# A change to a kernel

A Trainium2 kernel in raw Bass. Each change is traced through the code before it is run; then its result is given, and at the end why.

## The inputs

From the reference program:

~~~python
D_MODEL = 1024
BATCH = 1
SEQ = 1024
DEPTH = 1
FOX_HEAD_DIM = 64
FOX_WIDTH = D_MODEL // 2
FOX_HEADS = FOX_WIDTH // FOX_HEAD_DIM
Q_BLOCK = 128
MLSTM_HEADS = 4
MLSTM_WIDTH = D_MODEL // 2
MLSTM_HEAD_DIM = MLSTM_WIDTH // MLSTM_HEADS
CONV_WIDTH = 4
CHUNK = 128
D_FF = -(-8 * D_MODEL // (3 * 256)) * 256
EPS = 1e-6
IN_SPLIT_SIZES = (
    FOX_WIDTH, FOX_WIDTH, FOX_WIDTH, FOX_HEADS,
    MLSTM_WIDTH, MLSTM_WIDTH, MLSTM_WIDTH, MLSTM_HEADS, MLSTM_HEADS,
    MLSTM_WIDTH,
    D_MODEL, D_MODEL,
)
IN_WIDTH = sum(IN_SPLIT_SIZES)
kernel_name = 'fox_mlstm_gated_hybrid_block'
_drawn_inputs = setup_inputs
def setup_inputs(seed: int = 0) -> dict:
    key = jax.random.key(seed)
    ks = jax.random.split(key, 20)
    def nrm(k, shape, scale):
        return jax.random.normal(k, shape, jnp.float32) * scale
    return {
        'x': nrm(ks[0], (BATCH, SEQ, D_MODEL), 1.0),
        'g_mix': 1.0 + nrm(ks[1], (DEPTH, D_MODEL), 0.02),
        'w_in': nrm(ks[2], (DEPTH, D_MODEL, IN_WIDTH), D_MODEL ** -0.5),
        'b_fox_f': jnp.linspace(1.0, 4.0, FOX_HEADS)[None, :] + nrm(ks[3], (DEPTH, FOX_HEADS), 0.01),
        'g_q_fox': 1.0 + nrm(ks[4], (DEPTH, FOX_HEAD_DIM), 0.02),
        'g_k_fox': 1.0 + nrm(ks[5], (DEPTH, FOX_HEAD_DIM), 0.02),
        'conv_w': nrm(ks[6], (DEPTH, CONV_WIDTH, 2 * MLSTM_WIDTH), CONV_WIDTH ** -0.5),
        'conv_b': nrm(ks[7], (DEPTH, 2 * MLSTM_WIDTH), 0.01),
        'b_mlstm_i': nrm(ks[8], (DEPTH, MLSTM_HEADS), 0.1),
        'b_mlstm_f': jnp.linspace(3.0, 6.0, MLSTM_HEADS)[None, :] + nrm(ks[9], (DEPTH, MLSTM_HEADS), 0.01),
        'g_mlstm_h': 1.0 + nrm(ks[10], (DEPTH, MLSTM_WIDTH), 0.02),
        'w_fox_out': nrm(ks[11], (DEPTH, FOX_WIDTH, D_MODEL), FOX_WIDTH ** -0.5),
        'w_mlstm_out': nrm(ks[12], (DEPTH, MLSTM_WIDTH, D_MODEL), MLSTM_WIDTH ** -0.5),
        'w_o': nrm(ks[13], (DEPTH, D_MODEL, D_MODEL), D_MODEL ** -0.5),
        'g_ffn': 1.0 + nrm(ks[14], (DEPTH, D_MODEL), 0.02),
        'w_gate': nrm(ks[15], (DEPTH, D_MODEL, D_FF), D_MODEL ** -0.5),
        'w_up': nrm(ks[16], (DEPTH, D_MODEL, D_FF), D_MODEL ** -0.5),
        'w_down': nrm(ks[17], (DEPTH, D_FF, D_MODEL), D_FF ** -0.5),
    }
def setup_inputs(seed=0):
    import zlib
    import numpy as np
    out = dict(_drawn_inputs(seed))
    spreads = {}
    factors = {'g_mix': 3.843,
     'g_q_fox': 8.0,
     'g_k_fox': 8.0,
     'conv_b': 64.0,
     'b_mlstm_i': 64.0,
     'g_mlstm_h': 8.0,
     'g_ffn': 4.064}
    for name, (base, spread) in spreads.items():
        noise = np.random.default_rng([zlib.crc32(name.encode()), seed]).standard_normal(out[name].shape)
        drawn = base * np.exp(spread * noise) if base else spread * noise
        out[name] = __import__('jax').numpy.asarray(drawn.astype(out[name].dtype))
    for name, factor in factors.items():
        out[name] = (out[name] * factor).astype(out[name].dtype)
    return out
~~~

## The kernel

This version passes the check below. Parts that the changes do not touch are left out, as marked.

~~~python
from contextlib import ExitStack
import numpy as np
import concourse.bass as bass
from concourse import mybir
F32 = mybir.dt.float32
F32R = mybir.dt.float32r
BF16 = mybir.dt.bfloat16
ACT = mybir.ActivationFunctionType
ALU = mybir.AluOpType
AX_X = mybir.AxisListType.X
P = 128
SEQ = 1024
D_MODEL = 1024
KT = D_MODEL // P
TT = SEQ // P
HALF = SEQ // 2
FOX_HEADS, FOX_DIM = 8, 64
FOX_WIDTH = FOX_HEADS * FOX_DIM
PAIRS = FOX_HEADS // 2
ML_HEADS, ML_DIM = 4, 128
ML_WIDTH = ML_HEADS * ML_DIM
CHUNK = 128
CHUNKS = SEQ // CHUNK
# ... lines 24 to 29 left out
COL = {}
# ... lines 31 to 39 left out
RING = 3
U_GATES = 0
U_VALUES = 1
U_FOX = U_VALUES + 8
FOX_UNITS = 6
U_ML = U_FOX + PAIRS * FOX_UNITS
ML_UNITS = 3
ML_STEPS = CHUNKS // 2
U_MERGE = U_ML + ML_STEPS * ML_UNITS
U_FFN = U_MERGE + 2 * KT
# ... lines 50 to 56 left out
def ml_stores(q, j):
    before = 4 + 2 * PAIRS
    return before + 2 * q + (j == 2) if j % 2 == 0 else before + q
TURN_GAP, VALUES_GAP = 3, 6
ATTEND_AFTER = 12
def fox_schedule():
# ... lines 63 to 65 left out
        steps = half(j, h)
# ... lines 67 to 69 left out
    steps = 2 * TT
# ... lines 71 to 96 left out
        if e[0] == "half" and e[1] in (2, 3) and e[2] == 1:
            later += [(seen + 5 * n, ("conv", e[1], n)) for n in range(TAPS)] + [(seen + 21, ("silu", e[1]))]
# ... lines 99 to 106 stand in the diff
            if h == 0:
                out.append(("unit", j))
# ... lines 109 to 115 left out
    return out + steps
def turn_fill(s, part):
# ... lines 118 to 131 stand in the diff
    return ML_SETUP + ML_V_STEPS * q + ML_OFFSET[kind, c] + steps
def hybrid_block(nc, x, g_mix, w_in, b_fox_f, g_q_fox, g_k_fox, conv_w, conv_b, b_mlstm_i, b_mlstm_f,
                 g_mlstm_h, w_fox_out, w_mlstm_out, w_o, g_ffn, w_gate, w_up, w_down, out):
    fox_steps, ml_steps = fox_schedule(), ml_schedule()
    w_in, conv_w, w_fox_out, w_mlstm_out, w_o = w_in[0], conv_w[0], w_fox_out[0], w_mlstm_out[0], w_o[0]
    w_gate, w_up, w_down = w_gate[0], w_up[0], w_down[0]
    d_qk = nc.dram_tensor("d_qk", (2 * ML_HEADS, P, SEQ), F32, kind="Internal").ap()
    d_v = nc.dram_tensor("d_v", (TT, P, ML_WIDTH), F32, kind="Internal").ap()
    d_ob = nc.dram_tensor("d_ob", (ML_HEADS, P, SEQ), F32, kind="Internal").ap()
    d_g = nc.dram_tensor("d_g", (2 * KT, P, SEQ), F32, kind="Internal").ap()
    d_c = nc.dram_tensor("d_c", (2, FOX_HEADS, SEQ), F32, kind="Internal").ap()
    d_m = nc.dram_tensor("d_m", (2, ML_HEADS, SEQ), F32, kind="Internal").ap()
# ... lines 144 to 147 left out
    with ExitStack() as ctx:
        def sb(name, shape, dt=F32, where=ctx):
            return where.enter_context(nc.sbuf_tensor(name, shape, dt))
        def sem(name):
            return ctx.enter_context(nc.semaphore(name))
        actT_hi = sb("actT_hi", [P, KT, SEQ], F32R)
        actT_lo = sb("actT_lo", [P, KT, SEQ], F32R)
        W_hi = sb("W_hi", [P, RING, 1024], F32R)
        W_lo = sb("W_lo", [P, RING, 1024], F32R)
        W_raw = sb("W_raw", [P, RING, 1024])
        ident = sb("ident", [P, P])
# ... lines 159 to 164 left out
        g_ml = sb("g_ml", [P, ML_HEADS])
# ... lines 166 to 169 left out
        uT = sb("uT", [P, CHUNKS, ML_HEADS])
        emT = sb("emT", [P, CHUNKS, ML_HEADS])
        nmax = sb("nmax", [P, 2])
# ... lines 173 to 178 stand in the diff
            dump0 = sb("dump0", [P, 4, D_MODEL], where=early)
        with ExitStack() as gates:
            V = sb("V", [P, TT, FOX_WIDTH], where=gates)
            z = sb("z", [GATE_ROWS, SEQ], where=gates)
# ... lines 183 to 185 left out
            csum = sb("csum", [GATE_ROWS, SEQ], where=gates)
            negs = sb("negs", [GATE_ROWS, SEQ], where=gates)
            u_m = sb("u_m", [GATE_ROWS, 2, SEQ], where=gates)
            shift = sb("shift", [GATE_ROWS, SEQ], where=gates)
# ... lines 190 to 206 stand in the diff
            dump = sb("dump", [P, 4, D_MODEL], where=late)
        big = ctx.enter_context(nc.sbuf_tensor("big_region", [P, 2 * TT * D_MODEL], F32))
        with ExitStack() as fox:
# ... lines 210 to 235 stand in the diff
            return PS[:, bank:bank + 2, :].rearrange("p b n -> p (b n)")[:, 0:(s // 2 + 1) * P]
# ... lines 237 to 241 left out
        cols_set = sem("cols_set")
# ... lines 243 to 247 left out
        w_lo = sem("w_lo")
# ... lines 249 to 252 left out
        turned = sem("turned")
        act_hi = sem("act_hi")
        act_lo = sem("act_lo")
# ... lines 256 to 263 left out
        tile_mm = sem("tile_mm")
        tile_out = sem("tile_out")
# ... lines 266 to 281 left out
        tanh_set = sem("tanh_set")
# ... lines 283 to 297 stand in the diff
        mix_v = sem("mix_v")
# ... lines 299 to 308 left out
        def w_tile(parts, slot):
            return parts[:, slot, :].rearrange("p (k n) -> p k n", k=KT)
        def hi_lo(product, hi_a, lo_a, hi_b, lo_b, first, last):
            product(hi_a, hi_b, first, False)
            product(hi_a, lo_b, False, False)
            return product(lo_a, hi_b, False, last)
        block = ctx.enter_context(nc.Block())
        @block.tensor
        def _(pe):
            def product(dst):
                return lambda a, b, start, stop: pe.matmul(dst, a, b, start=start, stop=stop)
# ... lines 320 to 385 left out
            with pe.Fori(0, PAIRS) as p:
                for step in fox_steps:
# ... lines 388 to 439 left out
                    elif kind == "values":
# ... lines 441 to 447 left out
                        for b in range(i + 1):
                            head = bass.ds(p * P + hd * FOX_DIM, FOX_DIM)
                            last = pe.matmul(PS[:, 7, 0:FOX_DIM], probT[:, b, :], V[:, b, head],
# ... lines 451 to 453 left out
            with pe.Fori(0, ML_STEPS) as q:
                for step in ml_steps:
                    kind, *at = step
                    if kind == "unit":
                        j, = at
                        pe.wait_ge(w_lo, U_ML + ML_UNITS * q + j + 1)
                    elif kind == "dense":
                        j, h, a, b = at
                        done = 2 * FOX_UNITS * PAIRS + 2 * ML_UNITS * q + 2 * j + h
                        if a == 0:
                            pe.wait_ge(tile_out, done + 1)
                        last = dense(h, j % RING, h, a, b)
                        if b == 24:
# ... lines 467 to 478 stand in the diff
                        c, = at
                        pe.wait_ge(chunk_in[2][c], 16 * (q + 1))
# ... lines 481 to 487 stand in the diff
                        c, = at
# ... lines 489 to 509 stand in the diff
                    pe.wait_ge(x_add, X_START + 16 * tile + g - 3)
                    tok, cols = slice(t * P, (t + 1) * P), slice(c * 512, (c + 1) * 512)
                    last = hi_lo(product(PS[:, 4 + g % 4, :]), A_hi[:, a_slot, tok], A_lo[:, a_slot, tok],
                                 W_hi[:, slot, cols], W_lo[:, slot, cols], True, True)
                    last.then_inc(down_mm, 1)
# ... lines 515 to 541 stand in the diff
                for i in range(3):
                    n = U_MERGE + 2 * i + 1
                    branches(3 * r + i + 1, n + 6 * r, n % RING, n + 6 * r + 1, (n + 1) % RING, i)
            n = U_MERGE + 13
# ... lines 546 to 586 left out
        def _(act):
            def split(n, rounds=0):
                slot = n % RING
                act.wait_ge(w_raw[slot], 16 * raw_count(n, rounds))
                act.activation(W_hi[:, slot, :], W_raw[:, slot, :], ACT.Copy).then_inc(w_hi, 1)
            def squares(round_, tiles, arrived, src, dst):
                for t in tiles:
                    arrived(t)
                    if t >= 4:
                        act.wait_ge(sumsq, TT * round_ + t - 3)
                    act.activation(dst[:, t % 4, :], src[:, t, :], ACT.Square,
                                   accum_out=stat[:, 0, t:t + 1]).then_inc(sumsq, 1)
                    if t % 4 == 3:
                        act.wait_ge(sumsq, TT * round_ + t + 1)
                        act.activation(stat[:, 1, t - 3:t + 1], stat[:, 0, t - 3:t + 1], ACT.Sqrt,
# ... lines 602 to 608 stand in the diff
            act.activation(stat[:, 1, 0:1], eps_col[:], ACT.Sqrt).then_inc(table_in, 1)
# ... lines 610 to 612 left out
            act.activation(W_hi[:, 0, :], W_raw[:, 0, :], ACT.Copy).then_inc(w_hi, 1)
# ... lines 614 to 705 left out
            with act.Fori(0, ML_STEPS) as q:
                for step in ml_steps:
# ... lines 708 to 712 left out
                    elif kind == "half":
# ... lines 714 to 718 left out
                        act.activation(stage[:, j % 2, h * HALF:(h + 1) * HALF], PS[:, h, :], ACT.Tanh,
                                       scale=0.5).then_inc(tile_out, 1)
                    elif kind == "kq":
                        c, = at
                        act.wait_ge(ml_v, ml_at(q, "kq", c, 2))
                        act.activation(decay[:], decay[:], ACT.Exp).then_inc(decay_set, 1)
                    elif kind == "out":
                        c, = at
# ... lines 727 to 748 stand in the diff
                for i in range(3):
                    m = 3 * r + i + 1
                    act.wait_ge(down_mm, DOWN_START + 16 * (m - 1))
                    split(U_MERGE + 2 * i + 3, 2 * r)
                    merge_hi(m, (i + 1) % 3, 0)
                    act.wait_ge(br_mm, 4 * (m + 1))
# ... lines 755 to 803 left out
        def _(dve):
            def split(n, rounds=0):
                slot = n % RING
                dve.wait_ge(w_hi, n + RING * rounds + 1)
                dve.tensor_tensor(W_lo[:, slot, :], W_raw[:, slot, :], W_hi[:, slot, :].bitcast(F32),
                                  ALU.subtract).then_inc(w_lo, 1)
# ... lines 810 to 816 left out
            def norm_lo(round_, h, tiles):
                for k in tiles:
                    tokens = slice(h * HALF, (h + 1) * HALF)
# ... lines 820 to 834 left out
            dve.tensor_tensor(W_lo[:, 0, :], W_raw[:, 0, :], W_hi[:, 0, :].bitcast(F32),
                              ALU.subtract).then_inc(w_lo, 1)
            norm_lo(0, 0, range(KT))
            norm_lo(0, 1, range(KT))
# ... lines 839 to 844 stand in the diff
                dve.wait_ge(gate_mm, h + 1)
                dve.tensor_scalar(z[:, h * HALF:(h + 1) * HALF], PS[0:GATE_ROWS, h, :], gate_bias[:], None,
                                  ALU.add).then_inc(gate_v, 1)
# ... lines 848 to 889 left out
            with dve.Fori(0, PAIRS) as p:
                for step in fox_steps:
                    kind, *at = step
                    if kind == "unit":
                        j, = at
                        split(U_FOX + j + 2, FOX_UNITS // RING * p)
                    elif kind == "half":
                        j, h = at
                        n = 2 * FOX_UNITS * p + 2 * j + h
# ... lines 899 to 906 stand in the diff
                        tap = TAPS - 1 - n
                        if n == 0:
                            dve.wait_ge(tile_out, 2 * FOX_UNITS * p + 2 * j + 4)
                            dve.tensor_scalar(conv_acc[:], conv_in[:, tap:tap + SEQ], taps[:, tile, tap].opt(),
                                              taps[:, tile, TAPS].opt(), ALU.mult, ALU.add).then_inc(conv_step, 1)
# ... lines 912 to 916 left out
                    elif kind == "norm":
                        x_, h = at
                        tokens = slice(h * HALF, (h + 1) * HALF)
                        dst = (QA, KA)[x_]
# ... lines 921 to 955 left out
                    elif kind == "values":
                        s, = at
                        i, hd = divmod(s, 2)
                        n = 2 * TT * p + s
                        dve.wait_ge(rinv_set, n + 1)
# ... lines 961 to 967 stand in the diff
                    kind, *at = step
                    if kind == "unit":
                        j, = at
                        split(U_ML + j + 2, ML_UNITS // RING * q)
# ... lines 972 to 982 left out
                    chunk = bass.ds(2 * q + c, 1)
                    def step_done(n, kind=kind, c=c):
                        dve.wait_ge(ml_v, ml_at(q, kind, c, n))
                    def by_head(cols):
# ... lines 987 to 993 stand in the diff
                        u_cols = uT[:, chunk, :].rearrange("p a h -> p (a h)")
# ... lines 995 to 1001 stand in the diff
                                          ALU.mult).then_inc(ml_v, 1)
                        dve.tensor_tensor(kw[:], PS[:, 6, :].rearrange("p (h t) -> p h t", h=ML_HEADS),
                                          by_head(decay[:, :, CHUNK - 1]), ALU.mult).then_inc(ml_v, 1)
                    elif kind == "num":
# ... lines 1006 to 1020 left out
                        for b in range(2):
                            two = PS[:, 3 + b, 0:258].rearrange("p (h n) -> p h n", h=2)
                            dve.tensor_tensor(hb[:, 2 * b:2 * b + 2, :], two[:, :, 0:ML_DIM],
                                              hstat[:, 1, 2 * b:2 * b + 2].unsqueeze(2).to_broadcast([P, 2, ML_DIM]),
                                              ALU.mult).then_inc(ml_v, 1)
                    elif kind == "state":
# ... lines 1027 to 1033 stand in the diff
                        step_done(7, "num")
                        dve.tensor_reduce(hstat[:, 2, :], hb[:], AX_X, ALU.add).then_inc(ml_v, 1)
                        step_done(1)
                        dve.tensor_scalar(hstat[:, 2, :], hstat[:, 2, :], -1.0 / ML_DIM, None,
                                          ALU.mult).then_inc(ml_v, 1)
                        step_done(2)
                        dve.tensor_tensor(hb[:], hb[:], by_head(hstat[:, 2, :]), ALU.add).then_inc(ml_v, 1)
                        step_done(3)
                        dve.tensor_tensor(hsq[:], hb[:], hb[:], ALU.mult).then_inc(ml_v, 1)
                        step_done(4)
                        dve.tensor_reduce(hstat[:, 3, :], hsq[:], AX_X, ALU.add).then_inc(ml_v, 1)
# ... lines 1045 to 1067 stand in the diff
                    cols = slice(c * 512, (c + 1) * 512)
                    dve.wait_ge(x_add, X_START + 16 * (tile - 1) + g + 1)
                    dve.wait_ge(down_mm, DOWN_START + 16 * tile + g + 1)
                    dve.tensor_tensor(X[:, t, cols], X[:, t, cols], PS[:, 4 + g % 4, :],
                                      ALU.add).then_inc(x_add, 1)
            def a_lo_part(tile, h, a_slot, src):
                tokens = slice(h * HALF, (h + 1) * HALF)
# ... lines 1075 to 1077 left out
            def mix_fox(m):
                dve.wait_ge(g_in[0], 16 * (m + 1))
                for h in range(2):
                    tokens = slice(h * HALF, (h + 1) * HALF)
                    dve.wait_ge(br_mm, 4 * m + h + 1)
                    dve.tensor_tensor(sg[:, 0, tokens], PS[:, h, :], sg[:, 0, tokens], ALU.mult).then_inc(mix_v, 1)
            def mix_ml(m, h):
                tokens = slice(h * HALF, (h + 1) * HALF)
# ... lines 1086 to 1090 left out
            def merge_tile(m, n, rounds, a_slot):
# ... lines 1092 to 1096 left out
                a_lo_part(m, 0, a_slot, 0)
                add_down(m - 1, range(10, 16))
                mix_ml(m, 1)
# ... lines 1100 to 1106 stand in the diff
            for t in range(TT):
                dve.wait_ge(x_in[t], 32)
            with dve.Fori(0, 2) as r:
# ... lines 1110 to 1120 left out
            def glu_gate(m, h):
                tokens = slice(h * HALF, (h + 1) * HALF)
# ... lines 1123 to 1158 left out
        def _(sp):
# ... lines 1160 to 1171 left out
            for b, name in enumerate(("va", "vb")):
                for u in range(4):
# ... lines 1174 to 1176 left out
                    src = w_in[2 * u * P:2 * (u + 1) * P, COL[name]:COL[name] + 512]
# ... lines 1178 to 1186 left out
            def load_branches(n, slot, m):
# ... lines 1188 to 1191 left out
                sp.dma_start(raw[:, 4:8, :], w_cols(w_mlstm_out, P * m)).then_inc(w_raw[slot], 16)
            def load_rows(n, slot, w, tile):
                sp.wait_ge(w_lo, n - 2)
                sp.dma_start(W_raw[:, slot, :],
                             w.rearrange("(k p) n -> k p n", p=P)[bass.ds(tile, 1)].rearrange("a p n -> (a p) n"))\
# ... lines 1197 to 1206 stand in the diff
                    load_branches(n, (2 * i + 3) % RING, 3 * r + i + 2)
                    load_rows(n + 1, (2 * i + 4) % RING, w_o, 3 * r + i + 1)
            load_rows(U_MERGE + 15, 15 % RING, w_o, KT - 1)
            load(U_FFN, U_FFN % RING, w_cols(w_gate, 0))
            load(U_FFN + 1, (U_FFN + 1) % RING, w_cols(w_up, 0))
            with sp.Fori(0, FT // 2 - 1) as r:
                for i in range(2):
                    n = U_FFN + 6 * r + 3 * i + 2
                    slot = U_FFN + 3 * i + 2
# ... lines 1216 to 1229 left out
        def _(pool):
            def wait(signal, count):
                pool.wait_ge(signal, count)
                pool.sem_inc(transfer_due, 1)
# ... lines 1234 to 1265 left out
            for dst, src in ((d_c[0], csum[0:FOX_HEADS, :]), (d_c[1], negs[0:FOX_HEADS, :]),
                             (d_m[0], negs[rows, :]), (d_m[1], wi_em[rows, 0, :])):
                pool.dma_start(dst, src).then_inc(rows_out, 16)
            for t in range(TT):
                pool.wait_ge(val_out, TT + t + 1)
                pool.dma_start(d_v[t], stage[:, t % 2, 0:ML_WIDTH]).then_inc(stored[t % 2], 16)
            def store(dst, slot):
                pool.dma_start(dst, stage[:, slot, :]).then_inc(stored[slot], 16)
            def one(d, at):
# ... lines 1275 to 1303 stand in the diff
                    if kind == "half" and at[1] == 1:
                        j = at[0]
                        wait(tile_set, 4 * PAIRS + ML_UNITS * q + j + 1)
                        store(one(d_g, G_IN_FOX + ML_UNITS * q + j), j % 2)
                    elif kind == "out" and more:
# ... lines 1309 to 1328 stand in the diff
_INS = ["x", "g_mix", "w_in", "b_fox_f", "g_q_fox", "g_k_fox", "conv_w", "conv_b", "b_mlstm_i", "b_mlstm_f",
        "g_mlstm_h", "w_fox_out", "w_mlstm_out", "w_o", "g_ffn", "w_gate", "w_up", "w_down"]
# ... lines 1331 to 1343 left out
~~~

## The check

Each version is built for the chip and then run in the instruction-level simulator with its race detector on. The run must end, and the outputs must be finite and agree with the reference within bounds. A version can fail by a data race, a semaphore race, a deadlock, NaN or inf, wrong values, a read of memory that it has not written, or a refusal by the build. The simulator fills memory that was never written with NaN and refuses most reads of bytes that still belong to an earlier tile.

## Change 1, to the kernel above

~~~diff
--- before.py
+++ after.py
@@ -99,8 +99,9 @@
     assert not later
     return head + out + [x for a in attend[used:] for x in a]
 def ml_schedule():
-    steps = [("kq", 0), ("num", 0), ("state", 0), ("kq", 1), ("out", 0), ("num", 1), ("state", 1), ("out", 1)]
-    at = [0, 18, 36, 62, 66, 86, 106, 143]
+    steps = [("kq", 0), ("num", 0), ("state", 0), ("kq", 1), ("out", 0), ("num", 1), ("flip", 0), ("state", 1),
+             ("out", 1), ("flip", 1)]
+    at = [0, 18, 34, 54, 58, 74, 84, 90, 104, 138]
     out, seen = [], 0
     for j in range(ML_UNITS):
         for h in (0, 1):
@@ -118,14 +119,15 @@
     i = s // 2
     return (s if i < 4 else 8 + 2 * (s - 8)) + part
 FILLS = turn_fill(2 * TT - 1, 1) + 1
-ML_STEP_COUNT = {"kq": 5, "num": 7, "state": 4, "out": 7}
-ML_SETUP = 2
+ML_STEP_COUNT = {"kq": 5, "num": 7, "state": 4, "out": 7, "flip": 1}
+ML_SETUP = 3
 ML_OFFSET = {}
 ML_V_STEPS = 0
 for _step in ml_schedule():
     if _step[0] in ML_STEP_COUNT:
         ML_OFFSET[_step] = ML_V_STEPS
         ML_V_STEPS += ML_STEP_COUNT[_step[0]]
+Y_BANKS = (4, 5, 7, 6, 2, 3, 4, 5)
 X_START = 16
 DOWN_START = 16
 def ml_at(q, kind, c, steps):
@@ -173,6 +175,11 @@
         psumrow = sb("psumrow", [P, 2])
         rinv = sb("rinv", [P, 2])
         hstat = sb("hstat", [P, 6, ML_HEADS])
+        def chunk_buffers(n, where):
+            return (sb(f"qc{n}", [P, ML_HEADS, CHUNK], where=where), sb(f"kc{n}", [P, ML_HEADS, CHUNK], where=where),
+                    sb(f"vc{n}", [P, ML_HEADS, ML_DIM + 1], where=where),
+                    sb(f"m_rows{n}", [P, 2, ML_HEADS, CHUNK], where=where),
+                    sb(f"oc{n}", [P, ML_HEADS, CHUNK], where=where))
         with ExitStack() as early:
             X0 = sb("X0", [P, TT, D_MODEL], where=early)
             scale0 = sb("scale0", [P, TT, P], where=early)
@@ -190,17 +197,15 @@
             wi_em = sb("wi_em", [GATE_ROWS, 2, SEQ], where=gates)
             m_prev = sb("m_prev", [GATE_ROWS, CHUNKS], where=gates)
         with ExitStack() as mid:
-            V_ = sb("V_", [P, TT, FOX_WIDTH], where=mid)
+            sb("fox_V", [P, TT, FOX_WIDTH], where=mid)
             QA = sb("QA", [FOX_DIM + 2, 2, SEQ], where=mid)
             KA = sb("KA", [FOX_DIM + 2, 2, SEQ], where=mid)
             Y = sb("Y", [P, TT, FOX_WIDTH], where=mid)
-            HN = sb("HN", [P, CHUNKS, ML_WIDTH], where=mid)
+            YB = sb("YB", [P, ML_HEADS, SEQ], where=mid)
         with ExitStack() as mlp:
-            qc = sb("qc", [P, 2, ML_HEADS, CHUNK], where=mlp)
-            kc = sb("kc", [P, 2, ML_HEADS, CHUNK], where=mlp)
-            vc = sb("vc", [P, 2, ML_HEADS, ML_DIM + 1], where=mlp)
-            m_rows = sb("m_rows", [P, 2, 2, ML_HEADS, CHUNK], where=mlp)
+            chunk1 = chunk_buffers(1, mlp)
             state = sb("state", [P, ML_HEADS, ML_DIM + 1], where=mlp)
+            HN = sb("HN", [P, ML_WIDTH], where=mlp)
         with ExitStack() as late:
             X = sb("X", [P, TT, D_MODEL], where=late)
             scale = sb("scale", [P, TT, P], where=late)
@@ -210,26 +215,26 @@
             stage = sb("stage", [P, 2, SEQ], where=fox)
             sq = sb("sq", [P, HALF], where=fox)
             root = sb("root", [P, HALF], where=fox)
-            qk_raw = sb("qk_raw", [P, 2, SEQ], where=fox)
             prob = sb("prob", [P, 2, SEQ], where=fox)
             probT = sb("probT", [P, TT, P], where=fox)
+            qk_raw = sb("qk_raw", [P, 2, SEQ], where=fox)
             conv_in = sb("conv_in", [P, TAPS - 1 + SEQ], where=fox)
             conv_acc = sb("conv_acc", [P, SEQ], where=fox)
         with ExitStack() as mlt:
-            stage_ = sb("stage_", [P, 2, SEQ], where=mlt)
+            sb("ml_stage_", [P, 2, SEQ], where=mlt)
             decay = sb("decay", [P, ML_HEADS, CHUNK], where=mlt)
             qs = sb("qs", [P, ML_HEADS, CHUNK], where=mlt)
             sw = sb("sw", [P, ML_HEADS, CHUNK], where=mlt)
             kw = sb("kw", [P, ML_HEADS, ML_DIM], where=mlt)
             hb = sb("hb", [P, ML_HEADS, ML_DIM], where=mlt)
             hsq = sb("hsq", [P, ML_HEADS, ML_DIM], where=mlt)
-        with ExitStack() as turn:
-            sob = sb("sob", [P, ML_HEADS, SEQ], where=turn)
-            yb = sb("yb", [P, 2, HALF], where=turn)
+            sb("ml_probT_", [P, TT, P], where=mlt)
+            chunk0 = chunk_buffers(0, mlt)
         with ExitStack() as fin:
             A_hi = sb("A_hi", [P, 3, SEQ], F32R, where=fin)
             A_lo = sb("A_lo", [P, 3, SEQ], F32R, where=fin)
             sg = sb("sg", [P, 2, SEQ], where=fin)
+        qc, kc, vc, m_rows, oc = zip(chunk0, chunk1)
         PS = ctx.enter_context(nc.psum_tensor("PS", [P, 8, HALF], F32))
         def score_row(s):
             bank = 2 + 2 * (s % 2)
@@ -283,15 +288,14 @@
         conv_mul = sem("conv_mul")
         tile_set = sem("tile_set")
         stored = [sem("stored0"), sem("stored1")]
-        chunk_in = [[sem(f"{n}_in{b}") for b in range(2)] for n in ("qc", "kc", "vc", "mc", "wc")]
+        chunk_in = [[sem(f"{n}_in{b}") for b in range(2)] for n in ("qc", "kc", "vc", "mc", "wc", "oc")]
         kq_mm = sem("kq_mm")
         num_mm = sem("num_mm")
         state_mm = sem("state_mm")
         ml_v = sem("ml_v")
         decay_set = sem("decay_set")
         ml_root = sem("ml_root")
-        sob_in = sem("sob_in")
-        yb_set = sem("yb_set")
+        flip_mm = sem("flip_mm")
         g_in = [sem("ga_in"), sem("gb_in")]
         sg_set = sem("sg_set")
         br_mm = sem("br_mm")
@@ -467,12 +471,14 @@
                             last.then_inc(tile_mm, 1)
                     elif kind == "kq":
                         c, = at
+                        if c == 0:
+                            pe.wait_ge(ml_v, ML_SETUP + ML_V_STEPS * q)
                         for which in (0, 1):
                             pe.wait_ge(chunk_in[which][c], 16 * (q + 1))
                         for h in range(ML_HEADS):
-                            pe.transpose(PS[:, 6, h * P:(h + 1) * P], kc[:, c, h, :], ident[:])
+                            pe.transpose(PS[:, 6, h * P:(h + 1) * P], kc[c][:, h, :], ident[:])
                         for h in range(ML_HEADS):
-                            last = pe.matmul(PS[:, 2, h * P:(h + 1) * P], kc[:, c, h, :], qc[:, c, h, :],
+                            last = pe.matmul(PS[:, 2, h * P:(h + 1) * P], kc[c][:, h, :], qc[c][:, h, :],
                                              start=True, stop=True)
                         last.then_inc(kq_mm, 1)
                     elif kind == "num":
@@ -481,7 +487,7 @@
                         pe.wait_ge(ml_v, ml_at(q, "kq", c, 4))
                         for h in range(ML_HEADS):
                             dst = PS[:, 3 + h // 2, (h % 2) * 129:(h % 2 + 1) * 129]
-                            pe.matmul(dst, sw[:, h, :], vc[:, c, h, :], start=True, stop=False)
+                            pe.matmul(dst, sw[:, h, :], vc[c][:, h, :], start=True, stop=False)
                             last = pe.matmul(dst, qs[:, h, :], state[:, h, :], start=False, stop=True)
                         last.then_inc(num_mm, 1)
                     elif kind == "state":
@@ -489,21 +495,26 @@
                         pe.wait_ge(ml_v, ml_at(q, "kq", c, 5))
                         for h in range(ML_HEADS):
                             dst = PS[:, (5, 7)[h // 2], (h % 2) * 129:(h % 2 + 1) * 129]
-                            last = pe.matmul(dst, kw[:, h, :], vc[:, c, h, :], start=True, stop=True)
+                            last = pe.matmul(dst, kw[:, h, :], vc[c][:, h, :], start=True, stop=True)
                         last.then_inc(state_mm, 1)
-            pe.wait_ge(ml_v, ML_SETUP + ML_STEPS * ML_V_STEPS)
-            pe.wait_ge(tile_out, 2 + 2 * FOX_UNITS * PAIRS + 2 * ML_UNITS * ML_STEPS)
-            for k in range(KT):
-                src = Y if k < PAIRS else HN
-                for h in range(2):
-                    n = 2 * k + h
-                    if n >= 8:
-                        pe.wait_ge(act_lo, 2 * KT + n - 7)
+                    elif kind == "flip":
+                        c, = at
+                        pe.wait_ge(ml_v, ml_at(q, "out", c, 7))
+                        for h in range(ML_HEADS):
+                            last = pe.transpose(PS[:, 6, h * P:(h + 1) * P], HN[:, h * P:(h + 1) * P], ident[:])
+                        last.then_inc(flip_mm, 1)
+            def turn_y(pieces):
+                for n in pieces:
+                    h, k = divmod(n, PAIRS)
+                    if n >= 6:
+                        pe.wait_ge(act_lo, 2 * KT + n - 5)
                     for j in range(4):
-                        t = 4 * h + j
-                        last = pe.transpose(PS[:, n % 8, j * P:(j + 1) * P],
-                                            src[:, t, (k % 4) * P:(k % 4 + 1) * P], ident[:])
+                        last = pe.transpose(PS[:, Y_BANKS[n], j * P:(j + 1) * P],
+                                            Y[:, 4 * h + j, k * P:(k + 1) * P], ident[:])
                     last.then_inc(turned, 1)
+            pe.wait_ge(ml_v, ml_at(ML_STEPS - 1, "state", 1, 4))
+            pe.wait_ge(ml_v, ml_at(ML_STEPS - 1, "flip", 1, 1))
+            turn_y(range(6))
             def down(slot, a_slot, tile, groups):
                 for g in groups:
                     t, c = divmod(g, 2)
@@ -515,27 +526,38 @@
             def ready(n, tile):
                 pe.wait_ge(w_lo, n + 1)
                 pe.wait_ge(a_lo, 2 * (tile + 1))
-            def branches(m, n, slot, down_unit=None, down_slot=None, a_slot=None):
+            def branches(m, n, slot, down_unit, down_slot, a_slot):
                 pe.wait_ge(w_lo, n + 1)
                 hi, lo = w_tile(W_hi, slot), w_tile(W_lo, slot)
                 for b in range(2):
-                    if b and down_unit is not None:
+                    if b:
                         ready(down_unit, m - 1)
                     for h in range(2):
                         tokens = slice(h * HALF, (h + 1) * HALF)
-                        if down_unit is not None:
-                            pe.wait_ge(mix_v, 6 * (m - 1) + (1, 2, 3, 5)[2 * b + h])
+                        pe.wait_ge(mix_v, 6 * (m - 1) + (1, 2, 3, 5)[2 * b + h])
                         for i in range(4):
                             k = 4 * b + i
                             last = hi_lo(product(PS[:, 2 * b + h, :]), hi[:, k, :], lo[:, k, :],
                                          actT_hi[:, k, tokens], actT_lo[:, k, tokens], i == 0, i == 3)
                             if i == 3:
                                 last.then_inc(br_mm, 1)
-                            if b and down_unit is not None:
+                            if b:
                                 g = 8 * h + 2 * i
                                 down(down_slot, a_slot, m - 1, (g, g + 1))
-            pe.wait_ge(act_lo, 4 * KT)
-            branches(0, U_MERGE, 0)
+            pe.wait_ge(w_lo, U_MERGE + 1)
+            pe.wait_ge(tile_out, 2 + 2 * (U_MERGE - U_FOX))
+            hi, lo = w_tile(W_hi, 0), w_tile(W_lo, 0)
+            for b in range(2):
+                for h in range(2):
+                    tokens = slice(h * HALF, (h + 1) * HALF)
+                    for i in range(4):
+                        k = 4 * b + i
+                        pe.wait_ge(act_lo, 2 * KT + 8 * b + 4 * h + i + 1)
+                        last = hi_lo(product(PS[:, 2 * b + h, :]), hi[:, k, :], lo[:, k, :],
+                                     actT_hi[:, k, tokens], actT_lo[:, k, tokens], i == 0, i == 3)
+                    last.then_inc(br_mm, 1)
+                    if b == 0 and h == 0:
+                        turn_y((6, 7))
             pe.wait_ge(br_mm, 4)
             pe.sem_inc(down_mm, DOWN_START)
             with pe.Fori(0, 2) as r:
@@ -602,7 +624,7 @@
                                        bias=eps_col[:], scale=1.0 / D_MODEL).then_inc(rooted, 1)
             def norm_hi(round_, h, tiles):
                 for k in tiles:
-                    act.wait_ge(turned, 4 * KT * round_ + h * KT + k + 1)
+                    act.wait_ge(turned, 3 * KT * round_ + h * KT + k + 1)
                     act.activation(actT_hi[:, k, h * HALF:(h + 1) * HALF], PS[:, 4 * h + k % 4, :], ACT.Copy,
                                    scale=g_cols[:, round_, k:k + 1]).then_inc(act_hi, 1)
             act.wait_ge(cols_set, 1)
@@ -727,22 +749,27 @@
                         act.wait_ge(ml_v, ml_at(q, "out", c, 5))
                         act.activation(hstat[:, 4, :], hstat[:, 3, :], ACT.Sqrt, bias=eps_col[:],
                                        scale=1.0 / ML_DIM).then_inc(ml_root, 1)
-            for k in range(KT):
+            for b in range(2):
                 for h in range(2):
-                    n = 2 * k + h
-                    if k < PAIRS:
-                        act.wait_ge(turned, 2 * KT + n + 1)
-                        src = PS[:, n % 8, :]
-                    else:
-                        act.wait_ge(yb_set, n - 7)
-                        src = yb[:, h, :]
-                    act.activation(actT_hi[:, k, h * HALF:(h + 1) * HALF], src, ACT.Copy).then_inc(act_hi, 1)
+                    for i in range(4):
+                        n = 4 * h + i
+                        if b == 0:
+                            act.wait_ge(turned, 2 * KT + n + 1)
+                            src = PS[:, Y_BANKS[n], :]
+                        else:
+                            src = YB[:, i, h * HALF:(h + 1) * HALF]
+                        act.activation(actT_hi[:, 4 * b + i, h * HALF:(h + 1) * HALF], src,
+                                       ACT.Copy).then_inc(act_hi, 1)
+                if b == 0:
+                    act.wait_ge(tile_mm, 2 + 2 * (U_MERGE - U_FOX))
+                    split(U_MERGE + 2)
+                    act.wait_ge(ml_v, ML_SETUP + ML_STEPS * ML_V_STEPS)
             def merge_hi(m, a_slot, h):
                 act.wait_ge(mix_v, 6 * m + 4 + 2 * h)
                 act.activation(A_hi[:, a_slot, h * HALF:(h + 1) * HALF], sg[:, 0, h * HALF:(h + 1) * HALF],
                                ACT.Copy).then_inc(a_hi, 1)
-            act.wait_ge(tile_mm, 2 + 2 * (U_MERGE - U_FOX))
-            split(U_MERGE + 2)
+            act.wait_ge(stored[0], 16 * ml_stores(ML_STEPS, 0))
+            act.wait_ge(stored[1], 16 * ml_stores(ML_STEPS, 1))
             merge_hi(0, 0, 0)
             merge_hi(0, 0, 1)
             with act.Fori(0, 2) as r:
@@ -839,6 +866,7 @@
             split(1)
             dve.wait_ge(const_in, 16 * N_CONST)
             dve.tensor_scalar(g_qk[:, 0:1], g_qk[:, 0:1], FOX_DIM ** -0.5, None, ALU.mult).then_inc(cols_set, 1)
+            dve.tensor_scalar(g_ml[:], g_ml[:], 0.5, None, ALU.mult).then_inc(cols_set, 1)
             ml = slice(ROW_FB, ROW_FB + ML_HEADS)
             fx = slice(ROW_FA, ROW_FA + FOX_HEADS)
             for h in range(2):
@@ -899,8 +927,12 @@
                         if h == 0 or j < 4:
                             continue
                         dve.wait_ge(tile_out, n + 3)
-                        dve.tensor_scalar(stage[:, j % 2, :], stage[:, j % 2, :], 0.5, 0.5, ALU.mult,
-                                          ALU.add).then_inc(tile_set, 1)
+                        if j == 4:
+                            dve.tensor_scalar(stage[:, j % 2, :], stage[:, j % 2, :], 1.0, g_ml[:, bass.ds(p, 1)],
+                                              ALU.add, ALU.mult).then_inc(tile_set, 1)
+                        else:
+                            dve.tensor_scalar(stage[:, j % 2, :], stage[:, j % 2, :], 0.5, 0.5, ALU.mult,
+                                              ALU.add).then_inc(tile_set, 1)
                     elif kind == "conv":
                         j, n = at
                         tile = bass.ds(p + (j - 2) * ML_HEADS, 1)
@@ -961,7 +993,8 @@
                         dve.wait_ge(y_mm, n + 1)
                         dve.tensor_scalar(Y[:, i, bass.ds(p * P + hd * FOX_DIM, FOX_DIM)], PS[:, 7, 0:FOX_DIM],
                                           rinv[:, hd:hd + 1], None, ALU.mult).then_inc(y_set, 1)
-            dve.memset(vc[:, :, :, ML_DIM:ML_DIM + 1].rearrange("p b h n -> p (b h) n"), 1.0).then_inc(ml_v, 1)
+            for c in range(2):
+                dve.memset(vc[c][:, :, ML_DIM:ML_DIM + 1], 1.0).then_inc(ml_v, 1)
             dve.memset(state[:].rearrange("p h n -> p (h n)"), 0.0).then_inc(ml_v, 1)
             with dve.Fori(0, ML_STEPS) as q:
                 for step in ml_steps:
@@ -987,7 +1020,7 @@
                         return cols.unsqueeze(2).to_broadcast([P, ML_HEADS, CHUNK])
                     if kind == "kq":
                         dve.wait_ge(chunk_in[3][c], 16 * (q + 1))
-                        dve.tensor_tensor(decay[:], m_rows[:, c, 0, :, :],
+                        dve.tensor_tensor(decay[:], m_rows[c][:, 0, :, :],
                                           mask_ml[:].unsqueeze(1).to_broadcast([P, ML_HEADS, CHUNK]),
                                           ALU.add).then_inc(ml_v, 1)
                         step_done(1)
@@ -995,7 +1028,7 @@
                         dve.tensor_tensor(decay[:], decay[:], by_head(u_cols), ALU.add).then_inc(ml_v, 1)
                         dve.wait_ge(chunk_in[4][c], 16 * (q + 1))
                         dve.wait_ge(chunk_in[0][c], 16 * (q + 1))
-                        dve.tensor_tensor(qs[:], qc[:, c, :, :], m_rows[:, c, 1, :, :], ALU.mult).then_inc(ml_v, 1)
+                        dve.tensor_tensor(qs[:], qc[c][:], m_rows[c][:, 1, :, :], ALU.mult).then_inc(ml_v, 1)
                         dve.wait_ge(decay_set, 2 * q + c + 1)
                         dve.wait_ge(kq_mm, 2 * q + c + 1)
                         dve.tensor_tensor(sw[:], PS[:, 2, :].rearrange("p (h t) -> p h t", h=ML_HEADS), decay[:],
@@ -1027,7 +1060,7 @@
                         dve.wait_ge(state_mm, 2 * q + c + 1)
                         for h in range(ML_HEADS):
                             dve.scalar_tensor_tensor(
-                                state[:, h, :], state[:, h, :], m_rows[:, c, 1, h, CHUNK - 1:CHUNK],
+                                state[:, h, :], state[:, h, :], m_rows[c][:, 1, h, CHUNK - 1:CHUNK],
                                 PS[:, (5, 7)[h // 2], (h % 2) * 129:(h % 2 + 1) * 129], ALU.mult,
                                 ALU.add).then_inc(ml_v, 1)
                     elif kind == "out":
@@ -1045,23 +1078,21 @@
                         dve.wait_ge(ml_root, 2 * q + c + 1)
                         dve.reciprocal(hstat[:, 5, :], hstat[:, 4, :]).then_inc(ml_v, 1)
                         step_done(6)
-                        dve.tensor_tensor(HN[:, chunk, :].rearrange("p a (h n) -> p (a h) n", h=ML_HEADS), hb[:],
+                        dve.tensor_tensor(HN[:].rearrange("p (h n) -> p h n", h=ML_HEADS), hb[:],
                                           by_head(hstat[:, 5, :]), ALU.mult).then_inc(ml_v, 1)
-            dve.wait_ge(sob_in, 16)
-            for k in range(KT):
-                for h in range(2):
-                    n = 2 * k + h
-                    tokens = slice(h * HALF, (h + 1) * HALF)
-                    src = PS[:, n % 8, :]
-                    if k >= PAIRS:
-                        dve.wait_ge(turned, 2 * KT + n + 1)
-                        dve.scalar_tensor_tensor(yb[:, h, :], src, g_ml[:, k - PAIRS:k - PAIRS + 1],
-                                                 sob[:, k - PAIRS, tokens], ALU.mult, ALU.mult).then_inc(yb_set, 1)
-                        src = yb[:, h, :]
-                    dve.wait_ge(act_hi, 2 * KT + n + 1)
-                    dve.tensor_tensor(actT_lo[:, k, tokens], src, actT_hi[:, k, tokens].bitcast(F32),
-                                      ALU.subtract).then_inc(act_lo, 1)
-            split(U_MERGE + 2)
+                    elif kind == "flip":
+                        dve.wait_ge(flip_mm, 2 * q + c + 1)
+                        dve.wait_ge(chunk_in[5][c], 16 * (q + 1))
+                        dve.tensor_tensor(YB[:, :, bass.ds(CHUNK * (2 * q + c), CHUNK)],
+                                          PS[:, 6, :].rearrange("p (h t) -> p h t", h=ML_HEADS), oc[c][:],
+                                          ALU.mult).then_inc(ml_v, 1)
+            def piece_lo(b, h, i):
+                n = 4 * h + i
+                tokens = slice(h * HALF, (h + 1) * HALF)
+                src = YB[:, i, tokens] if b else PS[:, Y_BANKS[n], :]
+                dve.wait_ge(act_hi, 2 * KT + 8 * b + n + 1)
+                dve.tensor_tensor(actT_lo[:, 4 * b + i, tokens], src, actT_hi[:, 4 * b + i, tokens].bitcast(F32),
+                                  ALU.subtract).then_inc(act_lo, 1)
             def add_down(tile, groups=range(16)):
                 for g in groups:
                     t, c = divmod(g, 2)
@@ -1100,7 +1131,13 @@
                 split(n + 3, rounds)
                 a_lo_part(m, 1, a_slot, 0)
             dve.sem_inc(x_add, X_START)
+            for b, h in ((0, 0), (0, 1), (1, 0)):
+                for i in range(4):
+                    piece_lo(b, h, i)
             mix_fox(0)
+            for i in range(4):
+                piece_lo(1, 1, i)
+            split(U_MERGE + 2)
             for h in range(2):
                 mix_ml(0, h)
                 a_lo_part(0, h, 0, 0)
@@ -1197,10 +1234,10 @@
                     .then_inc(w_raw[slot], 16)
             load_branches(U_MERGE, 0, 0)
             load_branches(U_MERGE + 1, 1, 1)
+            load_rows(U_MERGE + 2, 2, w_o, 0)
             sp.wait_ge(ml_v, ML_SETUP + ML_STEPS * ML_V_STEPS)
             for t in range(TT):
                 sp.dma_start(X[:, t, :], x_tiles[t]).then_inc(x_in[t], 16)
-            load_rows(U_MERGE + 2, 2, w_o, 0)
             with sp.Fori(0, 2) as r:
                 for i in range(3):
                     n = U_MERGE + 6 * r + 2 * i + 3
@@ -1275,29 +1312,45 @@
                 return d[bass.ds(at, 1)].rearrange("a p n -> (a p) n")
             pool.wait_ge(rows_out, 64)
             pool.wait_ge(ones_set, 2)
-            with pool.Fori(0, PAIRS) as p:
+            def load_c(p):
                 wait(score_mm, 2 * TT * p + 1)
                 pair = bass.ds(2 * p, 2)
                 pool.dma_start(QA[FOX_DIM:FOX_DIM + 1, :, :], d_c[0:1, pair, :]).then_inc(c_in[0], 16)
                 pool.dma_start(KA[FOX_DIM + 1:FOX_DIM + 2, :, :], d_c[1:2, pair, :]).then_inc(c_in[1], 16)
-                for n, (d, at) in enumerate(((d_qk, p), (d_qk, p + ML_HEADS), (d_ob, p), (d_g, p))):
-                    wait(tile_set, 4 * p + n + 1)
-                    store(one(d, at), n % 2)
+            def store_tile(p, n):
+                wait(tile_set, 4 * p + n + 1)
+                store(one((d_qk, d_qk, d_ob, d_g)[n], p + ML_HEADS if n == 1 else p), n % 2)
+            def load_chunk(n, c):
+                tok = bass.ds(CHUNK * n, CHUNK)
+                for i in range(2):
+                    pool.dma_start(m_rows[c][:, i, :, :], d_m[i, :, tok].partition_broadcast(P))\
+                        .then_inc(chunk_in[3 + i][c], 16)
+                pool.dma_start(qc[c][:], d_qk[0:ML_HEADS, :, tok].rearrange("h p t -> p h t"))\
+                    .then_inc(chunk_in[0][c], 16)
+                pool.dma_start(kc[c][:], d_qk[ML_HEADS:2 * ML_HEADS, :, tok].rearrange("h p t -> p h t"))\
+                    .then_inc(chunk_in[1][c], 16)
+                pool.dma_start(vc[c][:, :, 0:ML_DIM],
+                               one(d_v, n).rearrange("p (h n) -> p h n", h=ML_HEADS)).then_inc(chunk_in[2][c], 16)
+            def load_o(n, c):
+                pool.dma_start(oc[c][:], d_ob[:, :, bass.ds(CHUNK * n, CHUNK)].rearrange("h p t -> p h t"))\
+                    .then_inc(chunk_in[5][c], 16)
+            with pool.Fori(0, PAIRS - 1) as p:
+                load_c(p)
+                for n in range(4):
+                    store_tile(p, n)
+            load_c(PAIRS - 1)
+            store_tile(PAIRS - 1, 0)
+            store_tile(PAIRS - 1, 1)
+            pool.wait_ge(stored[0], 16 * (4 + 2 * PAIRS - 1))
+            pool.wait_ge(stored[1], 16 * (4 + 2 * PAIRS - 1))
+            load_chunk(0, 0)
+            store_tile(PAIRS - 1, 2)
+            store_tile(PAIRS - 1, 3)
             pool.wait_ge(stored[0], 16 * (4 + 2 * PAIRS))
-            pool.wait_ge(stored[1], 16 * (4 + 2 * PAIRS))
+            load_o(0, 0)
             pool.wait_ge(ml_v, ML_SETUP)
-            def load_chunk(n, b):
-                tok = bass.ds(CHUNK * n, CHUNK)
-                pool.dma_start(m_rows[:, b, 0, :, :], d_m[0, :, tok].partition_broadcast(P))\
-                    .then_inc(chunk_in[3][b], 16)
-                pool.dma_start(m_rows[:, b, 1, :, :], d_m[1, :, tok].partition_broadcast(P))\
-                    .then_inc(chunk_in[4][b], 16)
-                pool.dma_start(qc[:, b, :, :], d_qk[0:ML_HEADS, :, tok].rearrange("h p t -> p h t"))\
-                    .then_inc(chunk_in[0][b], 16)
-                pool.dma_start(kc[:, b, :, :], d_qk[ML_HEADS:2 * ML_HEADS, :, tok].rearrange("h p t -> p h t"))\
-                    .then_inc(chunk_in[1][b], 16)
-                pool.dma_start(vc[:, b, :, 0:ML_DIM],
-                               one(d_v, n).rearrange("p (h n) -> p h n", h=ML_HEADS)).then_inc(chunk_in[2][b], 16)
+            load_chunk(1, 1)
+            load_o(1, 1)
             def ml_stage(q, more):
                 for step in ml_steps:
                     kind, *at = step
@@ -1309,20 +1362,23 @@
                         c, = at
                         wait(ml_v, ml_at(q, "state", c, 4))
                         load_chunk(2 * q + 2 + c, c)
-            load_chunk(0, 0)
-            load_chunk(1, 1)
+                    elif kind == "flip":
+                        c, = at
+                        wait(ml_v, ml_at(q, "flip", c, 1))
+                        if more:
+                            load_o(2 * q + 2 + c, c)
+                        elif c == 0:
+                            pool.wait_ge(stored[0], 16 * ml_stores(ML_STEPS - 1, 0))
+                            pool.wait_ge(stored[1], 16 * ml_stores(ML_STEPS - 1, 1))
+                            load_g(0)
+            def load_g(m):
+                for i in range(2):
+                    pool.dma_start(sg[:, i, :], one(d_g, m + KT * i)).then_inc(g_in[i], 16)
             with pool.Fori(0, ML_STEPS - 1) as q:
                 ml_stage(q, True)
             ml_stage(ML_STEPS - 1, False)
             pool.wait_ge(stored[0], 16 * ml_stores(ML_STEPS, 0))
             pool.wait_ge(stored[1], 16 * ml_stores(ML_STEPS, 1))
-            pool.wait_ge(ml_v, ML_SETUP + ML_STEPS * ML_V_STEPS)
-            pool.dma_start(sob[:], d_ob.rearrange("k p n -> p k n")).then_inc(sob_in, 16)
-            def load_g(m):
-                for i in range(2):
-                    pool.dma_start(sg[:, i, :], one(d_g, m + KT * i)).then_inc(g_in[i], 16)
-            pool.wait_ge(act_lo, 4 * KT)
-            load_g(0)
             with pool.Fori(1, KT) as m:
                 wait(a_lo, 2 * m)
                 load_g(m)
~~~

### Trace

1. Hunks in order.
   - `ml_schedule` gains ("flip",0) and ("flip",1) with a new `at` list. `ML_SETUP` goes 2 to 3, and `Y_BANKS` is added.
   - `chunk_buffers` makes qc, kc, vc, m_rows and oc per parity. YB takes the place of the large HN, and HN shrinks. chunk1, state and HN go in mlp.
   - The fox order becomes prob, probT, qk_raw. mlt gains chunk0, and `turn` is removed.
   - chunk_in gains "oc", and `flip_mm` replaces `sob_in` and `yb_set`.
   - PE: a kq guard, flip, `turn_y`, and an open-coded first branch.
   - ACT: the `turned` base 3*KT, piece order, early split(47), stored waits.
   - DVE: g_ml halved, the j == 4 formula, two memsets, flip, `piece_lo`.
   - SP: `load_rows` moved earlier. Pool: peeled last pair, early load_chunk(0,0), load_o, early load_g(0).

2. Layout of the big region. mid: 16384 + 8192 + 8192 + 16384 + YB 16384 = 65536 bytes, equal to `big_region`. mlp: chunk1 is 2048+2048+2064+4096+2048 = 12304; with state 2064 and HN 2048 that is 16416. HN therefore reaches a few bytes into QA. QA is dead by then, because DVE writes HN only after its last `y_mm` wait, which follows every score on the in-order PE. X covers 0..32768, which holds chunk1, state and HN but neither Y nor YB. SP waits for the final ml_v before loading X, so this closes.

3. Layout of the fox region. stage is 0..8192, sq and root end at 12288, prob at 20480, probT at 24576, qk_raw at 32768, then conv_in (4108) and conv_acc. In mlt the work buffers end at 20480, the pad at 24576, and chunk0 runs to about 36880. The mlt total is below the fox total of about 40972, so no space is added.

4. Does load_chunk(0,0) overwrite live fox data? It hits qk_raw and conv_in while prob and probT stay in use below 24576. Pool first waits both stored semaphores at 16*(4+8-1) = 176. The count per slot is 4 V stores, 6 from three pairs, and tile 0 or tile 1 of pair 3, which is 11. Tile 1 is the result of the last convolution, so conv_in has been read. The norm lines that read qk_raw are left out. The norm of units 0 and 1 precedes the scores, while tile 1 comes from unit 3 at `seen + 21`. No printed line contradicts the order. d_qk is complete at that count, and d_m was covered by `rows_out` 64.

5. Does the vc[0] memset collide with that early DMA? The DMA writes columns 0:128 of each 129-wide row and the memset writes column 128, so the bytes are disjoint. PE num waits for both chunk_in[2] and ml_v. Setup counts are 1+1+1 = 3 = `ML_SETUP`. load_chunk(1,1) lies over V and waits for ml_v 3.

6. ml_v per trip is 5+7+4+5+7+7+1+4+7+1 = 48, in the order kq0, num0, state0, kq1, out0, num1, flip0, state1, out1, flip1. Dense work is 3*2*24 = 144, and the last `at` is 138.

7. Bank 6. kq0 writes it after ml_v `ML_SETUP + 48q`, so flip1 of the previous trip has been read. kq1 follows PE state0, which waited for kq0 step 5. flip0 waits for out0 step 7, later in ml_v than kq1 step 5. flip1 waits for out1 step 7, after flip0. All closed.

8. HN. out1 rewrites it after DVE flip0, which waited for `flip_mm`. The next out0 follows flip1. For q=0 the waits are flip_mm 1 and 2, for q=3 they are 7 and 8. oc[c] waits 16*(q+1). load_o(2q+2+c, c) is issued after the flip of q, so oc is free and has one DMA at a time.

9. Can Pool's flip wait deadlock? flip0 stands at 84 and the j=1 store at 96. ACT writes stage slot 1 in trip q against stores of trip q-1, already issued. ACT's half (2,0) at 120 needs stage[0] freed by the j=0 store at 48, also issued. No cycle appears. Nothing printed depends on the extra `transfer_due` increments.

10. load_g(0) at q=3, flip0. sg is 24576..32768, over qc0, kc0, vc0 and the first part of m_rows0. state0 step 4 and `state_mm` are before flip0 in ml_v, so all those reads are done. stored[0] is waited at 16*18 and stored[1] at 16*15. The j=0 store of q=3 may be in flight as number 19. ACT had to see 18 complete before refilling that slot, so the wait cannot be met by mixed increments. It reads d_g[0] and d_g[8]; tile 8 is stored in q=1.

11. turn_y. Pieces 0..5 use banks 4,5,7,6,2,3 after ml_v of flip1, so every ML read is over. Banks 0 and 1 are not used by it; the branch waits for tile_out 2+72 = 74. Piece 6 (bank 4) waits for act_lo 17 and piece 7 (bank 5) for 18, which are pieces 0 and 1. Bank 2 of the branch holds piece 4; it is written after act_lo 25, and bank 3 after 29. Closed.

12. Counts after the turn. turned is 16+8 = 24 = 3*KT, as norm_hi round 1 now expects. act_hi and act_lo still add 16, giving 4*KT. ACT, DVE and PE agree on order 8b+4h+i. DVE mix_fox(0) waits for br_mm 1 and 2, needing act_lo 24, already given. PE b=1,h=1 needs 29..32, which DVE gives after mix_fox. No cycle.

13. Is YB ordered for ACT and DVE? ACT waits for the final ml_v before b=1. DVE waits for act_hi 25 and above, which carries that wait back to its own flip write. actT_hi is overwritten only after turned 17, following all dense products on PE.

14. split(47). W_raw slot 2 is loaded after w_lo 45, so unit 44 is finished. ACT waits for tile_mm 74 before W_hi, and DVE's W_lo write follows w_hi 48. merge_hi writes A_hi over stage only after stored 16*20 and 16*16, which match ml_stores(4, ·). A_lo lies over sw, kw, hb and hsq, all dead.

15. Values. The stage holds tanh(0.5x); (t+1)*0.5g = sigmoid(x)*g. Column p of g_ml is head p, and tile j=4 goes to d_ob. The flip gives HN transposed times oc, the same product as before, since g and the gate are per dimension. Flip takes one PSUM and one SBUF input into SBUF, which is legal. `cols_set` gets one later increment; the printed wait is for 1, and waits in left-out lines cannot be seen.

16. Weighing. No fault is found in the printed lines. The riskiest new access is load_chunk(0,0) over qk_raw and conv_in while the last pair still attends; the stored waits at 16*11 close it, with the norm order in left-out lines as the residual doubt. The extra `cols_set` and `transfer_due` increments are a smaller doubt. The forecast is a pass.

Verdict before the run: it passes the check (chance of passing: 80 in 100).

### Result

The version passed the check.

## Why change 1 passed

A near version deadlocked:

~~~text
DeadlockException: Deadlock detected!
simulate(): machine quiescent with 56 timeline(s) still parked — deadlock:
  core 0 I-2504: parked on SemWait { wait: SyncWait { sync_type: semaphore, id: 127, ant_name: Some("act_lo"), wait_mode: sem_ge_imm, wait_value: Some(33), wait_reg: None }, receive_overhead_ns: 29 }
  core 0 I-4060: parked on SemWait { wait: SyncWait { sync_type: semaphore, id: 125, ant_name: Some("turned"), wait_mode: sem_ge_imm, wait_value: Some(33), wait_reg: None }, receive_overhead_ns: 8 }
[cut]
~~~

From that version to this one:

~~~diff
--- before.py
+++ after.py
@@ -625,5 +625,5 @@
             def norm_hi(round_, h, tiles):
                 for k in tiles:
-                    act.wait_ge(turned, 4 * KT * round_ + h * KT + k + 1)
+                    act.wait_ge(turned, 3 * KT * round_ + h * KT + k + 1)
                     act.activation(actT_hi[:, k, h * HALF:(h + 1) * HALF], PS[:, 4 * h + k % 4, :], ACT.Copy,
                                    scale=g_cols[:, round_, k:k + 1]).then_inc(act_hi, 1)
~~~

The place most likely to break is a count. Before the change, all KT tiles in two halves were transposed by PE before the merge, so `turned` stood at 16 + 16 = 32 when the last norm began. `turn_y(range(6))` and `turn_y((6, 7))` now raise it 8 times, because the other eight pieces come straight from `YB`. It therefore stands at 16 + 8 = 24 = `3 * KT`.

The line that keeps this right is `act.wait_ge(turned, 3 * KT * round_ + h * KT + k + 1)`. Its first target in round 1 is 25, the first new transpose. In round 0 the term is zero, so nothing there moves.

The near version kept `4 * KT * round_`, so its first target was 33. The message shows a wait for `turned` at 33. That value needs nine further increments of `turned`, while ACT has drained no bank of this norm. The transposing engine is likely stopped by reused banks; its wait is in left-out lines. The other parked wait, `act_lo` 33, is one above the 32 pieces finished before that norm. The next `act_lo` increment follows an `act_hi` that ACT never gives. The rule is in the code: the base of a later semaphore target must equal the increments really made before that phase.

The trace in hindsight. The forecast was right. Step 12 decided it: "turned is 16+8 = 24 = 3*KT, as norm_hi round 1 now expects", and the near version's wait for 33 confirms it. The recounts hold: 65536 bytes for the mid region, 36880 for mlt, 176 for the early stored waits, 48 ml_v steps a trip, and stored 18, 15, 20 and 16. Step 4 rested on left-out norm lines, step 9 and step 10 on ACT's left-out wait before it refills the stage (step 10 also on the value of `G_IN_FOX`), and step 15 on unseen `cols_set` waits. The pass settles, for the simulator, the doubts over the early `load_chunk(0, 0)`, `cols_set` and `transfer_due`. Nothing was run on a chip.

To carry over. When a change removes or adds increments of a semaphore that a later phase also waits on, recount its total at the phase boundary and compare it with the base constant in every later wait.
